# A change to a kernel

A Trainium2 kernel in Tile. Each change is traced through the code before it is run; then its result is given, and at the end why.

## The inputs

From the reference program:

~~~python
D_MODEL = 1024
BATCH = 1
SEQ = 256
DEPTH = 2
GRID_W = 64
CTX_LEN = 256
HEAD_DIM = 64
A_HEADS = 4
A_KV_HEADS = 2
A_BLOCK = 128
A_WINDOW = 128
ROPE_BASE = 10000.0
SSD_HEADS = 8
SSD_HEAD_DIM = 64
SSD_INNER = SSD_HEADS * SSD_HEAD_DIM
SSD_GROUPS = 2
SSD_STATE = 64
SSD_CONV = 5
SSD_CHUNK = 128
SSD_CONV_DIM = SSD_INNER + 2 * SSD_GROUPS * SSD_STATE
NA_HEADS = 4
NA_WIN_ROWS = 8
NA_WIN_COLS = 16
A_WIDTH = A_HEADS * HEAD_DIM
NA_WIDTH = NA_HEADS * HEAD_DIM
D_MIX = A_WIDTH + SSD_INNER + NA_WIDTH
A_IN = (A_HEADS + 2 * A_KV_HEADS) * HEAD_DIM
SSD_IN = SSD_INNER + SSD_CONV_DIM + 2 * SSD_HEADS
NA_IN = 3 * NA_WIDTH
N_IN = A_IN + SSD_IN + NA_IN
MOE_GROUPS = 4
MOE_EXPERTS = 8
MOE_TOPK = 2
D_EXPERT = 256
N_MOD = 6
RMS_EPS = 1e-6
NEG_INF = -1e30
kernel_name = 'hybrid_parallel_heads_diffusion_trunk'
F32 = jnp.float32
~~~

The reference program's inputs, by name, type and shape:

~~~text
x: float32 [1, 256, 1024]
c: float32 [1, 1024]
ctx: float32 [1, 256, 1024]
c_ctx: float32 [1024]
w_mod: float32 [2, 1024, 6144]
b_mod: float32 [2, 6144]
g_mix: float32 [2, 1024]
w_in: float32 [2, 1024, 2576]
attn_sink: float32 [2, 4]
ssd_conv_w: float32 [2, 5, 768]
ssd_conv_b: float32 [2, 768]
ssd_dt_bias: float32 [2, 2, 8]
ssd_a_log: float32 [2, 2, 8]
ssd_d: float32 [2, 8]
ssd_norm_g: float32 [2, 512]
na_rpb: float32 [2, 4, 15, 31]
w_out: float32 [2, 1024, 1024]
g_ffn: float32 [2, 1024]
w_router_group: float32 [2, 1024, 4]
b_router_group: float32 [2, 4]
w_router_expert: float32 [2, 1024, 32]
b_router_expert: float32 [2, 32]
w_exp_gate: float32 [2, 4, 8, 1024, 256]
w_exp_up: float32 [2, 4, 8, 1024, 256]
w_exp_down: float32 [2, 4, 8, 256, 1024]
g_final: float32 [1024]
~~~

## The kernel

This version passes the check below. Parts that the changes do not touch are left out, as marked.

~~~python
from contextlib import ExitStack
import concourse.bass as bass
import concourse.tile as tile
from concourse import mybir
from concourse._compat import with_exitstack
F32 = mybir.dt.float32
FR = mybir.dt.float32r
BF = mybir.dt.bfloat16
I32 = mybir.dt.int32
AF = mybir.ActivationFunctionType
ALU = mybir.AluOpType
AX = mybir.AxisListType
PSUM = bass.MemoryType.PSUM
DRAM = bass.MemoryType.DRAM
P = 128
D = 1024
KD = 8
EPS = 1e-6
BIGIDX = float(1 << 20)
SLOTS = 64
NEXP = 32
def _columns(*widths):
    out, n = {}, 0
    for name, w in widths:
        out[name] = (n, w)
        n += w
    return out, n
_CCOLS, NCC = _columns(("ident", 128), ("iota", 128), ("w4", 4), ("w8", 8), ("hlc", 12), ("sel", 2),
                      ("bm0", 16))
_MCOLS, NMC = _columns(("triLE", 128), ("triGE", 128), ("cos", 256), ("sin", 256), ("sf", 128), ("sb", 128),
# ... lines 31 to 33 left out
def backbone(ctx: ExitStack, tc, I, out, dbg=None):
    nc = tc.nc
    V, S, G, T = nc.vector, nc.scalar, nc.gpsimd, nc.tensor
    def dump(name, ap):
        if dbg is not None and name in dbg:
            nc.scalar.dma_start(dbg[name], ap)
    per = ctx.enter_context(tc.tile_pool(name="per", bufs=1))
    ring = ctx.enter_context(tc.tile_pool(name="ring", bufs=1))
    o1 = ctx.enter_context(tc.tile_pool(name="o1", bufs=1))
    psum = ctx.enter_context(tc.tile_pool(name="psum", bufs=1, space=PSUM))
    dram = ctx.enter_context(tc.tile_pool(name="dram", bufs=1, space=DRAM))
    BANKS = {"mm": 2, "sp": 2, "tp": 1, "ys": 1, "sd": 1, "mod": 1}
    def ps(tag, shape=(P, 512)):
        return psum.tile(list(shape), F32, tag=tag, name=tag, bufs=BANKS[tag])
    RING = {"w": 3, "x4": 4, "sp": 2, "xn": 1, "m": 1}
    NRING2 = (4, 5)
    def slot(tag, dtype=F32):
        return ring.tile([P, 2048], dtype, tag=tag, name=tag, bufs=RING[tag])
    def unit(src, tag="w", line=None):
        n = src.shape[-1]
        t = slot(tag)
        i_ = nc.sync.dma_start(t[:, :n], src)
        if line:
            line(i_)
        return t
    def bcast_row(tile_, src, eng=nc.scalar):
        eng.dma_start(tile_, bass.AP(tensor=src.tensor, offset=src.offset, ap=[[0, P]] + list(src.ap)[-1:]))
    class Line:
        def __init__(self):
            self.last = None
        def __call__(self, i_):
            if self.last is not None:
                tc.add_manual_dep(i_.ins, self.last.ins.name,
                                  mybir.DependencyInfo(mybir.DependencyClass.NoSync, mybir.DependencyReason.DATA),
                                  reason="order on an engine")
            self.last = i_
    def ordered(line, i_):
        if line:
            line(i_)
    x01 = [per.tile([P, 2, D], F32, name=f"x{i}") for i in range(2)]
    X = [x01[t // 2][:, t % 2] for t in range(4)]
    cst = per.tile([P, NCC], F32, name="cst")
    onesb = per.tile([P, P], BF, name="onesb")
    sbb = per.tile([P, P], BF, name="sbb")
    gmx = per.tile([P, 2, 2, KD], F32, name="gmx")
    ssx = per.tile([P, 4, 2], F32, name="ssx")
    nhalf = per.tile([P, 4], F32, name="nhalf")
    V.memset(nhalf, -0.5)
    V.memset(onesb, 1.0)
    def C(name):
        o, n = _CCOLS[name]
        return cst[:, o:o + n]
    ident = C("ident")
    modrow = dram.tile([2, 2, 4, D], F32, name="modrow")
    h2d = dram.tile([512, D], F32, name="h2d")
    MD = {}
    def mod_setup(pool, first):
        cc = pool.tile([P, KD, 32], F32, name="cc")
        bm = pool.tile([24, 512], F32, name="bm")
        cin = pool.tile([P, 3, KD, 2], F32, name="cin")
# ... lines 94 to 107 left out
        MD.update(cc=cc, bm=bm, pool=pool, m=slot("m"))
    mcols = {}
    def mod_gen(l, q):
        p = ps("mod")
# ... lines 112 to 124 left out
        msb = MD["pool"].tile([P, 512], F32, tag="msb", name="msb", bufs=1)
        V.tensor_copy(msb, p)
        mc = per.tile([P, 2, KD, 2], F32, name=f"mc{l}{q}")
        p = ps("mod", (P, 4, 4, 32))
# ... lines 129 to 132 left out
        if q != 1:
            ac = per.tile([P, KD, 2], F32, name=f"ac{l}{q}")
# ... lines 135 to 144 left out
    def chain(*gens):
        for g in gens:
            yield from g
    def row(l, j, m, tile_):
        bcast_row(tile_, modrow[l, j, m - 2], nc.sync)
    def rstd_of(pool, ss, n, cnt, line=None, dve_line=None):
        ms = pool.tile([P, cnt], F32, tag="ms", name="ms")
        rs = pool.tile([P, cnt], F32, tag="rs", name="rs")
        i_ = V.tensor_scalar(ms, ss, 1.0 / n, EPS, op0=ALU.mult, op1=ALU.add)
        if dve_line:
            dve_line(i_)
        i_ = G.tensor_tensor(rs, ms, nhalf[:, 0:cnt], op=ALU.pow)
        if line:
            line(i_)
        return rs
    def eight(n, dtype=F32):
        m = 2048 // n
        ts = [o1.tile([P, m, n], dtype, tag=tag, name=tag) for tag in (("oA", "oB") if m == 4 else ("oA",))]
        def at(k, cols=slice(0, n), n_=None):
            return ts[k // m][:, k % m if n_ is None else slice(k % m, k % m + n_), cols]
        return at
    ncopy = [0]
    def pcopy(dst, src):
        ncopy[0] += 1
        if ncopy[0] % 2:
            S.copy(dst, src)
        else:
            V.tensor_copy(dst, src)
    def squares(t, hv, bank="sp"):
        S.activation(ps(bank), X[t][:, hv * 512:(hv + 1) * 512], AF.Square, accum_out=ssx[:, t, hv:hv + 1])
    def split(w, n, eng=V):
        wh, wl = (a[:, :n] for a in slot("sp", FR).rearrange("p (a n) -> a p n", a=2))
        S.copy(wh, w)
        eng.tensor_tensor(wl, w, wh.bitcast(F32), op=ALU.subtract)
        return wh, wl
    def wunit(l, u):
        if (l, u) in pre:
            return pre.pop((l, u))
        return unit(I["win"][l, u], line=load_line if l else None)
    pre = {}
    def mixers(l):
        need_ctx = l == 0
        NTK = 512
        nq = NTK if need_ctx else 256
        with ExitStack() as es:
            big = es.enter_context(tc.tile_pool(name=f"abig{l}", bufs=1))
            tp = es.enter_context(tc.tile_pool(name=f"atmp{l}", bufs=1))
            sm = es.enter_context(tc.tile_pool(name=f"asm{l}", bufs=6))
            def s2(shape, name):
                return tp.tile([P] + shape, F32, tag="s2", name=name, bufs=6)
            def t4(shape, name, dtype=F32):
                return tp.tile([P] + shape, dtype, tag="t4", name=name, bufs=4)
            def t2(shape, name):
                return tp.tile([P] + shape, F32, tag="t2", name=name, bufs=5)
# ... lines 199 to 201 left out
            def fetch_slab(m):
                if m in (0, 4, 7):
                    t = big.tile([P, 6, NTK], F32, tag="xc", name="xc").rearrange("p k n -> p (k n)")[:, 0:2048]
                else:
                    t = MD["m"] if m in (2, 6) else slot("w" if m == 3 else "xn")
                nc.sync.dma_start(t, I["wmod"][0, 0, m])
                slabs.append(t)
# ... lines 209 to 219 left out
            cstm = big.tile([P, NMC0], F32, name="cstm")
            masks = big.tile([P, 4 * P], FR, name="masks")
            identb = big.tile([P, P], BF, name="identb")
            mb = big.tile([P, 2, P], BF, name="mb")
            if l == 0:
                V.tensor_copy(identb, ident)
            cw = big.tile([P, 6, 5], F32, name="cw")
            cb = big.tile([P, 6], F32, name="cb")
            dcol = big.tile([P, 4], F32, name="dcol")
            gcol = big.tile([P, 4], F32, name="gcol")
            dtb = big.tile([P, 16], F32, name="dtb")
            alg = big.tile([P, 16], F32, name="alg")
            snk = big.tile([P, 4], F32, name="snk")
# ... lines 233 to 249 left out
            def M_(name):
                o, n = _MCOLS[name]
                return cstm[:, o:o + n]
# ... lines 253 to 257 left out
            def xh(k, ts=slice(0, NTK), n=1):
                return xh_[k // 4][:, k % 4:k % 4 + n, ts]
            def xl(k, ts=slice(0, NTK), n=1):
                return xl_[k // 4][:, k % 4:k % 4 + n, ts]
            def modulate(k, n, s, x_, eng=V):
                seg = slice(s * 256, (s + 1) * 256)
                start_dve(V.tensor_copy(xh(k, seg, n), x_))
                eng.tensor_tensor(xl(k, seg, n), x_, xh(k, seg, n).bitcast(F32), op=ALU.subtract)
            def transposed(k2, s, xn):
                p = ps(("sp", "sp", "ys", "sd", "tp", "mod", "ys", "sd")[2 * k2 + s], (P, 2, 256))
                for kk in range(2):
                    for i in range(2):
                        k = k2 * 2 + kk
                        T.transpose(p[:, kk, i * P:(i + 1) * P], xn[i][:, k * P:(k + 1) * P], ident)
                return p
            class Tiles:
                def __init__(self, order):
                    self.order, self.w, self.ahead = list(order), {}, None
                    self.fetch()
                def fetch(self):
                    if not self.order:
                        self.ahead = None
                        return
                    u, ti = self.order.pop(0)
                    if u not in self.w:
                        self.w = {u: wunit(l, u)}
                    self.ahead = pre.pop((l, u, ti), None) or split(self.w[u][:, ti * 1024:(ti + 1) * 1024], 1024)
                def next(self, n=NTK):
                    wh, wl = (a.rearrange("p (k m) -> p k m", k=KD) for a in self.ahead)
                    self.fetch()
                    p = ps("mm")
                    for k in range(KD):
                        T.matmul(p[:, :n], wh[:, k], xh(k, slice(0, n))[:, 0], start=(k == 0), stop=False)
                        T.matmul(p[:, :n], wh[:, k], xl(k, slice(0, n))[:, 0], start=False, stop=False)
                        T.matmul(p[:, :n], wl[:, k], xh(k, slice(0, n))[:, 0], start=False, stop=(k == KD - 1))
                    return p
            parts = []
            def part(i):
                parts.append([a.rearrange("p (k m) -> p k m", k=2) for a in
                              split(w01[i // 2][:, (i % 2) * 1024:(i % 2 + 1) * 1024], 1024, G)])
            def main(k, tiles):
                wh, wl = (a[:, k % 2] for a in parts[k // 2])
                for c in tiles:
                    cs = slice(c * P, (c + 1) * P)
                    start_pe(T.matmul(acc[c], wh[:, cs], xh(k)[:, 0], start=(k == 0), stop=False))
                    start_pe(T.matmul(acc[c], wh[:, cs], xl(k)[:, 0], start=False, stop=False))
                    start_pe(T.matmul(acc[c], wl[:, cs], xh(k)[:, 0], start=False, stop=(k == KD - 1)))
            if l == 0:
                acc = [ps("mm"), ps("mm"), ps("sp"), ps("sp")]
# ... lines 307 to 317 left out
                s1 = sm.tile([P, 4], F32, tag="ss", name="s1")
# ... lines 319 to 321 left out
                mc = per.tile([P, 2, KD, 2], F32, name="mc00")
                ac = per.tile([P, KD, 2], F32, name="ac00")
                bc = mc[:, 0]
                bm0 = C("bm0").rearrange("p (j k) -> p j k", j=2)
                def product(m):
                    w = slabs[m].rearrange("p (k n) -> p k n", k=KD)
                    p = ps("mod")
                    for k in range(KD):
                        g = slice(32 * (k % 4), 32 * (k % 4) + 32)
                        start_pe(T.matmul(p[g, 0:256], MD["cc"][:, k, :], w[:, k], start=(k < 4), stop=(k >= 4)))
                    t = s2([2, P], "mrow")
                    start_dve(V.tensor_copy(t.rearrange("p j n -> p (j n)"), p[:, 0:256]))
                    return t
                def columns(m, t):
                    p = ps("sd")
# ... lines 337 to 384 left out
            else:
# ... lines 386 to 389 left out
                s1 = sm.tile([P, 4], F32, tag="ss", name="s1")
# ... lines 391 to 414 left out
                def part(i):
                    w = ws[i // 2][:, (i % 2) * 2 * n:(i % 2 + 1) * 2 * n]
                    return [a.rearrange("p (k m) -> p k m", k=2) for a in split(w, 2 * n)]
# ... lines 418 to 436 left out
            xc = big.tile([P, 6, NTK], F32, tag="xc", name="xc")
# ... lines 438 to 457 left out
            vt = big.tile([P, 4, 384], F32, name="vt")
            dt = big.tile([P, 4, 16], F32, name="dt")
# ... lines 460 to 467 left out
            ab = sm.tile([P, 4, 16], F32, tag="sp0", name="ab", bufs=1)
            ee = sm.tile([P, 4, 16], F32, tag="sp1", name="ee", bufs=1)
            e2 = sm.tile([P, 4, 16], F32, tag="sp2", name="e2", bufs=1)
            q = sm.tile([P, 4, 16], F32, tag="sp3", name="q", bufs=1)
# ... lines 472 to 485 left out
            avh = big.tile([P, 4, 16], FR, name="avh")
            avl = big.tile([P, 4, 16], FR, name="avl")
# ... lines 488 to 490 left out
            p = ps("sd")
# ... lines 492 to 494 left out
            wd = big.tile([P, 2, 4, 8], F32, name="wd")
            tot = big.tile([P, 4, 2, 4], F32, name="tot")
# ... lines 497 to 502 left out
            Bn = big.tile([P, 4, P], F32, name="Bn")
            for t in range(4):
                p = ps("sd", (P, 4, P))
# ... lines 506 to 508 left out
            pB = ps("sd", (P, 4, P))
# ... lines 510 to 513 left out
            def state(t, d):
                xd = s2([8, 64], "xd")
                for g in range(2):
                    V.tensor_tensor(xd[:, 4 * g:4 * g + 4], xnat[:, t].rearrange("p (c g n) -> p g c n", c=4, g=2)[:, g],
                                    wd[:, d, t, 4 * g:4 * g + 4, None].to_broadcast([P, 4, 64]), op=ALU.mult)
                p = ps("sd")
                for g in range(2):
                    T.matmul(p[64 * g:64 * g + 64, 0:256], Bn[:, t, 64 * g:64 * g + 64],
                             xd[:, 4 * g:4 * g + 4, :].rearrange("p h n -> p (h n)"), start=True, stop=True)
                return p[:, 0:256].rearrange("p (h n) -> p h n", h=4)
            prev = {}
            def advance(st0, t, d, st, name):
                o = big.tile([P, 4, 64], F32, name=name)
                V.tensor_tensor(o, st0, tot[:, t, d, :, None].to_broadcast([P, 4, 64]), op=ALU.mult)
                V.tensor_tensor(o, o, st, op=ALU.add)
                return o
            cf = big.tile([P, 4, 64], F32, name="cf")
            V.tensor_copy(cf, state(2, 0))
            cbk = big.tile([P, 4, 64], F32, name="cbk")
# ... lines 533 to 540 left out
            def ssd_chunk(t):
                tok = slice(t * P, (t + 1) * P)
                M = {}
# ... lines 544 to 555 left out
                    p = ps("sd", (P, 4, P))
# ... lines 557 to 564 left out
                for g in range(2):
                    rows = slice(64 * g, 64 * g + 64)
                    p = ps("sd", (P, 4, P))
# ... lines 568 to 570 left out
                    E = s2([4, P], "E")
# ... lines 572 to 578 left out
                    pc = ps("sd")
# ... lines 580 to 583 left out
                psY = ps("ys", (P, 4, P))
# ... lines 585 to 597 left out
            def silu_half(dst, p, n):
                zh = s2([512], "zh")
                S.activation(zh[:, :n], p[:, :n], AF.Copy, scale=0.5)
                th = s2([512], "zt")
                S.activation(th[:, :n], p[:, :n], AF.Tanh, scale=0.5)
                V.scalar_tensor_tensor(dst, th[:, :n], 1.0, zh[:, :n], op0=ALU.add, op1=ALU.mult)
            def z_tile(i, p):
                silu_half(oT(2 + i), p, NTK)
            def natural(u, post):
                ws = [wunit(l, u), wunit(l, u + 1)]
                outs = [ps("mm"), ps("mm")]
# ... lines 609 to 618 left out
            def z_post(y, p):
                silu_half(y, p, 512)
                return [oT(2, n_=4)]
            def q_post(y, p):
                S.activation(y, p, AF.Copy, scale=0.125)
                return [oT(0, n_=2), oT(6, n_=2)]
            def ssd_gate(s):
                seg = slice(s * 256, (s + 1) * 256)
                pn = ps("sd")
# ... lines 628 to 639 left out
                pb = ps("sd")
# ... lines 641 to 646 left out
            def rope(x_):
                sh = s2([256], "sh")
                V.stream_shuffle(sh, x_, [i ^ 16 for i in range(32)])
                V.tensor_tensor(sh, sh, M_("sin"), op=ALU.mult)
                V.tensor_tensor(x_, x_, M_("cos"), op=ALU.mult)
                V.tensor_tensor(x_, x_, sh, op=ALU.add)
            def attn_pair(kT, seg, voff, oidx, sinks=None, wmask=False, bias=None):
# ... lines 654 to 656 left out
                PT = [t4([4, 256], "PT") for _ in range(2)]
                for qb in range(2):
# ... lines 659 to 662 left out
                        sp = ps("sp")
# ... lines 664 to 666 left out
                    for hf in range(2):
# ... lines 668 to 673 left out
                        mx = sm.tile([P, 1], F32, tag="mx", name="mx")
# ... lines 675 to 680 left out
                        l_ = sm.tile([P, 1], F32, tag="l", name="l_")
                        S.activation(pr[:, :n], sp[:, :n], AF.Exp, bias=mx, accum_out=l_)
                        if sinks is not None:
                            es_ = sm.tile([P, 1], F32, tag="es", name="es_")
# ... lines 685 to 698 left out
            kA = big.tile([P, NTK], F32, name="kA")
            kN = big.tile([P, 2, NTK], F32, name="kN")
# ... lines 701 to 703 left out
            def attn_A(i):
                attn_pair(kA, 0, (0, 64), i, sinks=(i, 2 + i), wmask=True)
                if need_ctx:
                    attn_pair(kA, 1, (0, 64), i, sinks=(i, 2 + i))
            def attn_N(i):
                nb = []
                for hf in range(2):
                    b_ = t2([2, 256], "nb")
                    nc.scalar.dma_start(b_, I["nab"][l, 2 * i + hf])
                    nb.append(b_)
                vo = (128 + 128 * i, 128 + 128 * i + 64)
                attn_pair(kN[:, i], 0, vo, 6 + i, bias=nb)
                if need_ctx:
                    attn_pair(kN[:, i], 1, vo, 6 + i)
            def q_tile(i, p):
                S.activation(oT(i), p, AF.Copy, scale=0.125)
            if need_ctx:
                tl = Tiles([(5, 0), (5, 1), (6, 0), (6, 1), (7, 0), (7, 1), (8, 0), (8, 1), (9, 0), (9, 1), (10, 0)])
                def tile_():
                    p = tl.next()
                    mods(l, 2)
                    return p
# ... lines 726 to 730 left out
                rope(oT(1, slice(0, 256)))
                S.copy(kN[:, 0], tile_())
                attn_A(0)
                attn_A(1)
                q_tile(6, tile_())
                q_tile(7, tile_())
                S.copy(kN[:, 1], tile_())
                attn_N(0)
                for i in range(4):
# ... lines 740 to 743 left out
            else:
                tl = Tiles([(5, 0), (5, 1), (6, 0)])
                S.copy(kA, tl.next())
                rope(kA[:, 0:256])
                S.copy(kN[:, 0], tl.next())
                S.copy(kN[:, 1], tl.next())
                mods(l, 4)
                natural(7, q_post)
                mods(l, 4)
                rope(oT(0, slice(0, 256)))
                rope(oT(1, slice(0, 256)))
                attn_A(0)
                mods(l, 6)
# ... lines 757 to 764 left out
            for k in range(KD):
                dump(f"oT{l}{k}", oT(k))
        return oT
    def projection_and_experts(l, oT):
        nt = 4 if l == 0 else 2
        nj = 2 if l == 0 else 1
        with ExitStack() as es:
            big = es.enter_context(tc.tile_pool(name=f"bbig{l}", bufs=1))
            tmp = es.enter_context(tc.tile_pool(name=f"btmp{l}", bufs=1))
            sm = es.enter_context(tc.tile_pool(name=f"bsm{l}", bufs=2))
            rt = es.enter_context(tc.tile_pool(name=f"brt{l}", bufs=1))
            ring2 = es.enter_context(tc.tile_pool(name=f"ring2{l}", bufs=1))
            def ta(shape, name, dtype=F32):
                return tmp.tile([P] + shape, dtype, tag="ta", name=name, bufs=2)
            def ab(name):
                return tmp.tile([P, D], F32, tag="ab", name=name, bufs=2)
            def tmp8(tag):
                return tmp.tile([P, 2048], F32, tag=tag, name=tag)
            def spare(dtype=F32):
                return slot("m" if l == 0 else "x4", dtype)
            R2 = NRING2[l]
            more = [] if l == 0 else ["x1"]
            if l == 0:
                first_turn = ["sp"] + 4 * ["x4"] + ["m"] + R2 * ["w2"] + 3 * ["w"] + ["sp", "oB", "xn", "ab8", "tb"]
            else:
                first_turn = ["sp"] + 4 * ["x4"] + ["m", "tb"] + R2 * ["w2"] + more + 3 * ["w"] + ["sp", "oB", "xn"]
            rest_turn = 4 * ["x4"] + ["xn"] + R2 * ["w2"] + ([] if l == 0 else ["oB"] + 2 * ["sp"] + ["m"] + more)
            early = {0: "g2", 2: "tb", 3: "ta"} if l == 0 else {3: "ta"}
            c_ = [c for c in [*range(88), *range(90, 94), 88, 89, 94, 95] if c not in early]
            turn = {c: first_turn[j % len(first_turn)] for j, c in enumerate(c_)}
            turn.update(early)
            fetched, extra = {}, [0]
            fetch_line = Line()
            route_line = Line()
            def eunit(c, rest=False, eng=nc.sync, part=None, line=None):
                if c in fetched:
                    return fetched.pop(c)
                p_, i, e = c // 6, c % 6 // 2, c % 2
                src = I["wexp"][l, p_ + 16 * e, i]
                if rest:
                    tag = rest_turn[extra[0] % len(rest_turn)]
                    extra[0] += 1
                else:
                    tag = turn[c]
                line = fetch_line if eng is G else line
                if tag == "ta":
                    hs = [ta([D], "w4") for _ in range(2)]
                    for h in range(2):
                        ordered(line, eng.dma_start(hs[h], src[:, h * D:(h + 1) * D]))
                    return hs
                if tag in RING:
                    t = slot(tag)
                elif tag == "x1":
                    t = x01[1].rearrange("p t n -> p (t n)")
                elif tag == "oB":
                    t = o1.tile([P, 2048], F32, tag="oB", name="oB")
                elif tag in ("tb", "ab8"):
                    t = tmp8(tag)
                elif tag == "g2":
                    t = big.tile([P, 2048], F32, tag="g2", name="g2")
                else:
                    t = ring2.tile([P, 2048], F32, tag="w2", name="w2", bufs=R2)
                if part:
                    part.append((t, src))
                else:
                    ordered(line, eng.dma_start(t, src))
                return [t[:, h * D:(h + 1) * D] for h in range(2)]
            def prefetch(*cs, line=None):
                for c in cs:
                    fetched[c] = eunit(c, line=line)
            wo = [unit(I["wout"][l, i], "w" if i < 3 else "sp").rearrange("p (k n) -> p k n", k=4) for i in range(4)]
            gr = slot("xn").rearrange("p (j n) -> p j n", j=2)
            for j in range(nj):
                row(l, j, 2, gr[:, j])
            prefetch(*((0, 1, *range(4, 9)) if l == 0 else (0, 1, 2, *range(4, 8))))
            wr = sm.tile([P, KD, 36], F32, tag="selg", name="wr", bufs=1)
            nc.sync.dma_start(wr, I["wr"][l])
            br = big.tile([P, 36], F32, name="br")
            bcast_row(br, I["br"][l], nc.sync)
            iotk = big.tile([P, P], F32, name="iotk")
            bcast_row(iotk, I["iotk"], nc.sync)
            on_pe = l == 1
            a2, b2 = [], []
            if not on_pe:
                gf = ta([D], "gf")
                bcast_row(gf, I["gffn"][l], nc.sync)
            for j in range(0 if on_pe else nj):
                a_, b_ = (ab("a2"), ab("b2")) if j == 0 else [tmp8("ab8").rearrange("p (i n) -> p i n", i=2)] * 2
                if j:
                    a_, b_ = a_[:, 0], b_[:, 1]
                row(l, j, 4, a_)
                row(l, j, 3, b_)
                V.scalar_tensor_tensor(a_, a_, 1.0, gf, op0=ALU.add, op1=ALU.mult)
                a2.append(a_)
                b2.append(b_)
            prefetch(*range(9, 13) if l == 0 else range(8, 14))
            wra, lb = [], []
            for j in range(nj):
# ... lines 863 to 866 left out
                l_ = big.tile([P, 36], F32, name=f"lb{j}")
                V.tensor_tensor(l_, p[:, 0:36], br, op=ALU.add)
                w_ = wr if j == nj - 1 else big.tile([P, KD, 36], F32, name=f"wra{j}")
# ... lines 870 to 872 left out
            def rtile(shape, name, dtype=F32):
                return rt.tile([P] + shape, dtype, name=name)
            hlc = C("hlc").rearrange("p (t c) -> p t c", t=4)
            L = rtile([nt, 36], "L")
# ... lines 877 to 880 left out
            O2 = sm.tile([P, nt, 2, 32], F32, tag="hT", name="O2", bufs=1)
# ... lines 882 to 884 left out
            if on_pe:
                SV = rtile([nt, 16], "SV")
                h2h = big.tile([P, nt, D], FR, name="h2h")
                h2l = big.tile([P, nt, D], FR, tag="h2l", name="h2l")
# ... lines 889 to 894 left out
            def over(x_, *shape):
                return x_.to_broadcast([P] + list(shape))
            def small(shape, name):
                return sm.tile([P] + shape, F32, tag=name, name=name, bufs=1)
            def first_max(src, w, shape, m_, o_, name):
                c_ = small(shape[:2], name)
                wb = over(C(w)[:, None, None, :], *shape)
                V.tensor_reduce(m_, src, axis=AX.X, op=ALU.max)
                V.tensor_tensor(o_, src, over(m_[:, :, :, None], *shape), op=ALU.is_equal)
                V.tensor_tensor(o_, o_, wb, op=ALU.mult)
                V.tensor_reduce(c_, o_, axis=AX.X, op=ALU.max)
                V.tensor_tensor(o_, wb, over(c_[:, :, :, None], *shape), op=ALU.is_equal)
            def route(t0, t1):
                n = t1 - t0
                ts = slice(t0, t1)
                le = L[:, ts, 4:36].rearrange("p t (g e) -> p t g e", g=4)
                os_ = [O2[:, ts, k].rearrange("p t (g e) -> p t g e", g=4) for k in range(2)]
                sel = sm.tile([P, 256], F32, tag="hg", name="sel", bufs=1)[:, 0:32 * n]
                sel = sel.rearrange("p (t g e) -> p t g e", t=n, g=4)
                first_max(le, "w8", [n, 4, 8], m1[:, ts], os_[0], "c1")
                V.scalar_tensor_tensor(sel, os_[0], -1e30, le, op0=ALU.mult, op1=ALU.add)
                first_max(sel, "w8", [n, 4, 8], m2[:, ts], os_[1], "c2")
                first_max(L[:, ts, None, 0:4], "w4", [n, 1, 4], gmax[:, ts], gone[:, ts], "cg")
                for o_ in os_:
                    V.tensor_tensor(o_, o_, over(gone[:, ts].rearrange("p t o g -> p t g o"), n, 4, 8), op=ALU.mult)
                V.tensor_tensor(Mb[:, ts], O2[:, ts, 0], O2[:, ts, 1], op=ALU.add)
            def rank(t0, t1, line=None):
                n = t1 - t0
                ts = slice(t0, t1)
                pp = ps("ys")[:, 0:32 * n].rearrange("p (t e) -> p t e", t=n)
                T.matmul(pp, onesb, base[:, ts], start=True, stop=False)
                for t in range(t0, t1):
                    for t_ in range(t + 1):
                        T.matmul(pp[:, t - t0], sbb if t_ == t else onesb, Mb[:, t_, :],
                                 start=False, stop=(t == t1 - 1 and t_ == t))
                ordered(line, V.tensor_tensor(O16[:, ts], O2[:, ts, :, 0:16], O2[:, ts, :, 16:32], op=ALU.add))
                for k in range(2):
                    ordered(line, V.tensor_tensor(Bc[:, k, ts], over(O16[:, ts, k, None, :], n, 3, 16),
                                                  over(hlc[:, ts, :, None], n, 3, 16), op=ALU.mult))
                ordered(line, V.tensor_tensor(O2[:, ts], O2[:, ts], over(pp[:, :, None, :], n, 2, 32), op=ALU.mult))
                ordered(line, V.tensor_reduce(pos[:, ts], O2[:, ts], axis=AX.X, op=ALU.add))
            def table(A_, t0, t1, line=None):
                n = t1 - t0
                ts = slice(t0, t1)
                for k in range(2):
                    ordered(line, V.tensor_tensor(A_[:, k, ts], over(C("iota")[:, None, :], n, P),
                                                  over(pos[:, ts, k:k + 1], n, P), op=ALU.is_equal))
                if on_pe:
                    sv = small([n, 16], "sv")
                    V.tensor_tensor(SV[:, ts], O16[:, ts, 0], over(pos[:, ts, 0:1], n, 16), op=ALU.mult)
                    V.tensor_tensor(sv, O16[:, ts, 1], over(pos[:, ts, 1:2], n, 16), op=ALU.mult)
                    V.tensor_tensor(SV[:, ts], SV[:, ts], sv, op=ALU.add)
            def slots(A_, src, dst, bank):
                p = ps(bank)
                for t in range(nt):
                    for k in range(2):
                        T.matmul(p[:, 0:48], A_[:, k, t], src[:, k, t].rearrange("p c n -> p (c n)"),
                                 start=(k == 0 and t == 0), stop=(k == 1 and t == nt - 1))
                V.tensor_reduce(dst, p[:, 0:48].rearrange("p (c n) -> p n c", c=3), axis=AX.X, op=ALU.add)
            def weights():
                ge, gs, e2 = small([nt, 4], "ge"), small([nt, 1], "gs"), small([nt, 1], "e2")
                route_line(V.tensor_tensor(m2, m2, m1, op=ALU.subtract))
                V.tensor_tensor(ge, L[:, :, 0:4], over(gmax, nt, 4), op=ALU.subtract)
                V.tensor_tensor(m2, m2, gone[:, :, 0], op=ALU.mult)
                S.activation(ge, ge, AF.Exp)
                V.tensor_reduce(e2, m2[:, :, None, :], axis=AX.X, op=ALU.add)
                S.activation(e2, e2, AF.Exp)
                V.tensor_reduce(gs, ge[:, :, None, :], axis=AX.X, op=ALU.add)
                V.scalar_tensor_tensor(gs, e2, 1.0, gs, op0=ALU.add, op1=ALU.mult)
                V.reciprocal(wk[:, :, 0:1], gs)
                V.tensor_tensor(wk[:, :, 1:2], wk[:, :, 0:1], e2, op=ALU.mult)
                wr_ = small([nt, 2], "wr_")
                V.tensor_copy(wp[:, :, 0], wk)
                V.tensor_tensor(wr_, wk, wp[:, :, 0], op=ALU.subtract)
                V.tensor_copy(wp[:, :, 1], wr_)
                V.tensor_tensor(wr_, wr_, wp[:, :, 1], op=ALU.subtract)
                V.tensor_copy(wp[:, :, 2], wr_)
                for k in range(2):
                    V.tensor_tensor(Bw[:, k], over(O16[:, :, k, None, :], nt, 3, 16),
                                    over(wp[:, :, :, k:k + 1], nt, 3, 16), op=ALU.mult)
            def project(t, hv, line=None):
                cs = slice(hv * 512, (hv + 1) * 512)
                p = ps("mm")
                for k in range(KD):
                    T.matmul(p, oT(k, slice(t * P, (t + 1) * P)), wo[2 * hv + k // 4][:, k % 4, :],
                             start=(k == 0), stop=(k == KD - 1))
                ordered(line, V.tensor_tensor(p, p, gr[:, t // 2, cs], op=ALU.mult))
                ordered(line, V.tensor_tensor(X[t][:, cs], X[t][:, cs], p, op=ALU.add))
                squares(t, hv, "mod")
            for t in range(nt):
                project(t, 0)
            prefetch(*((13, 14) if l == 0 else (14, 15)))
            if not on_pe:
                h2b = tmp8("tb").rearrange("p (i n) -> p i n", i=2)
            A1 = sm.tile([P, 2, nt, P], BF, tag="st", name="A1", bufs=1)
            for t in range(nt):
                last = t == nt - 1
                j = t // 2
                line = Line() if last else None
                xT = ta([KD, P], "xT")
                if not on_pe:
                    h2 = ab("h2") if last else h2b[:, t % 2]
                    if last:
                        G.tensor_tensor(h2[:, 0:512], X[t][:, 0:512], a2[j][:, 0:512], op=ALU.mult)
                def transposed(k4):
                    p = ps("sp", (P, 4, P))
                    for k in range(4):
                        T.transpose(p[:, k, :], X[t][:, (k4 * 4 + k) * P:(k4 * 4 + k + 1) * P], ident)
                    return p
                if last:
                    if not on_pe:
                        prefetch(2, line=load_line)
                    route(0, t)
                S.copy(xT[:, 0:4, :], transposed(0))
                project(t, 1, line)
                if last:
                    if not on_pe:
                        prefetch(15, line=load_line)
                    rank(0, t, line)
                pl = ps("tp")
                def logits(ks):
                    for k in ks:
                        T.matmul(pl[:, 0:36], xT[:, k, :], wra[j][:, k, :], start=(k == 0), stop=(k == KD - 1))
                logits(range(4))
                p = transposed(1)
                ordered(line, V.tensor_copy(xT[:, 4:6, :], p[:, 0:2]))
                S.copy(xT[:, 6:8, :], p[:, 2:4])
                logits(range(4, KD))
                if last and not on_pe:
                    prefetch(3, line=load_line)
                if last:
                    xg1 = o1.tile([P, 2, D], F32, tag="oA", name="xg_")
                s1 = sm.tile([P, 1], F32, tag="s1", name="s1")
                ordered(line, V.tensor_tensor(s1, ssx[:, t, 0:1], ssx[:, t, 1:2], op=ALU.add))
                if last and not on_pe:
                    G.tensor_tensor(h2[:, 512:D], X[t][:, 512:D], a2[j][:, 512:D], op=ALU.mult)
                rs = rstd_of(sm, s1, D, 1, dve_line=line)
                if last:
                    table(A1, 0, t, line)
                    if not on_pe:
                        line(V.scalar_tensor_tensor(h2[:, 0:512], h2[:, 0:512], rs, b2[j][:, 0:512], op0=ALU.mult,
                                                    op1=ALU.add))
                        S.activation(h2[:, 512:D], h2[:, 512:D], AF.Copy, scale=rs)
                        G.tensor_tensor(h2[:, 512:D], h2[:, 512:D], b2[j][:, 512:D], op=ALU.add)
                ordered(line, V.scalar_tensor_tensor(L[:, t, :], pl[:, 0:36], rs, lb[j], op0=ALU.mult, op1=ALU.add))
                if last:
                    route(t, nt)
                    rank(t, nt)
                    table(A1, t, nt)
                if on_pe:
                    S.activation(h2h[:, t], X[t], AF.Copy, scale=rs)
                    if last:
                        xr = xg1[:, 0]
                        S.activation(xr, X[t], AF.Copy, scale=rs)
                        G.tensor_tensor(h2l[:, t], xr, h2h[:, t].bitcast(F32), op=ALU.subtract)
                    else:
                        V.scalar_tensor_tensor(h2l[:, t], X[t], rs, h2h[:, t].bitcast(F32), op0=ALU.mult,
                                               op1=ALU.subtract)
                else:
                    for hv in range(2):
                        cs = slice(hv * 512, (hv + 1) * 512)
                        if not last:
                            V.scalar_tensor_tensor(h2[:, cs], X[t][:, cs], rs, a2[j][:, cs], op0=ALU.mult, op1=ALU.mult)
                            G.tensor_tensor(h2[:, cs], h2[:, cs], b2[j][:, cs], op=ALU.add)
                        i_ = (nc.sync if last else nc.scalar).dma_start(h2d[t * P:(t + 1) * P, cs], h2[:, cs])
                        if last:
                            load_line(i_)
            for i in range(2):
                dump(f"xa{l}{i}", x01[i])
# ... lines 1064 to 1069 left out
            if l == 0:
                prefetch(16, line=load_line)
            else:
                prefetch(3)
            g2 = []
            def rows_g2():
                t = big.tile([P, 2 * D if l == 0 else D], F32, tag="g2", name="g2")
                for j in range(nj):
                    g2.append(t[:, j * D:(j + 1) * D])
                    row(l, j, 5, g2[j])
            if l:
                rows_g2()
            def tokens(t):
                if not on_pe:
                    for i in range(2):
                        G.memset(t[:, i, :], 0.0)
                return t
            tokens(xg1)
            def fetch_tokens(xg_, itok, p_):
                if p_ < 16:
                    fetch_line(G.indirect_dma_start(xg_[:, p_ % 2, :], None, h2d[0:nt * P, :],
                                                    bass.IndirectOffsetOnAxis(ap=itok[:, p_:p_ + 1], axis=0),
                                                    bounds_check=nt * P - 1, oob_is_err=False))
            def moe_round(first):
                A_, xg_ = A1, xg1
                if not (first or on_pe):
                    xg_ = tokens(slot("m").rearrange("p (i n) -> p i n", i=2))
                if not first:
                    A_ = sm.tile([P, 2, nt, P], BF, tag="st", name="A_", bufs=1)
                    table(A_, 0, nt)
                tokv = sm.tile([P, 16], F32, tag="tokv", name="tokv")
                slots(A_, Bc, tokv, "ys")
                if not on_pe:
                    itok = sm.tile([P, 16], I32, tag="itok", name="itok")
                    i_ = V.tensor_scalar_add(itok, tokv, BIGIDX)
                    if first:
                        route_line(i_)
                    for p_ in range(2):
                        fetch_tokens(xg_, itok, p_)
                    if first:
                        fetched.update({c: eunit(c, eng=G) for c in (17, 18)})
                if first:
                    weights()
                tokt = sm.tile([P, nt, 16], F32, tag="tokt", name="tokt")
                for t in range(nt):
                    V.tensor_scalar_add(tokt[:, t], tokv, -float(t * P))
                wsl = sm.tile([P, 16], F32, tag="wsl", name="wsl")
                slots(A_, Bw, wsl, "sd")
                if nj == 2:
                    isx = sm.tile([P, 16], F32, tag="isx", name="isx")
                    isc = sm.tile([P, 16], F32, tag="isc", name="isc")
# ... lines 1121 to 1128 left out
                def gather_pe(q):
                    a_, b_ = mcols[l, 1, "a"], mcols[l, 1, "b"]
                    sel = sm.tile([P, nt, 2, P], FR, tag="selg", name="sel_", bufs=1)
                    for t in range(nt):
# ... lines 1133 to 1136 left out
                    for k2 in range(4):
                        pq = ps("sp", (P, 2, 2 * P))
# ... lines 1139 to 1144 left out
                        k = 2 * k2
                        S.activation(xT[:, k], pq[:, 0], AF.Identity, bias=b_[:, k, 0:1], scale=a_[:, k, 0:1])
                        k = 2 * k2 + 1
                        V.tensor_scalar(xT[:, k], pq[:, 1], a_[:, k, 0:1], b_[:, k, 0:1], op0=ALU.mult, op1=ALU.add)
                    return [xT[:, :, 0:P], xT[:, :, P:2 * P]]
                def gather_dma(p_):
                    xT = ab("xT").rearrange("p (k n) -> p k n", k=KD)
                    for k4 in range(2):
                        pq = ps("sp", (P, 4, P))
                        for k in range(4):
                            kk = k4 * 4 + k
                            behind(T.transpose(pq[:, k, :], xg_[:, p_ % 2, kk * P:(kk + 1) * P], ident))
                        pcopy(xT[:, k4 * 4:k4 * 4 + 4, :], pq)
                    fetch_tokens(xg_, itok, p_ + 2)
                    return xT
                def gate_up(ph, xT, ws, ks):
                    for k in ks:
                        for e in range(2):
                            behind(T.matmul(ph[64 * e:64 * e + 64, :], xT[:, k, 64 * e:64 * e + 64],
                                            ws[e][k // 4][k % 4 // 2][:, k % 2 * 512:k % 2 * 512 + 512],
                                            start=(k == 0), stop=(k == KD - 1)))
                def silu_up(ph):
                    hg = sm.tile([P, 256], F32, tag="hg", name="hg", bufs=1)
                    S.activation(hg, ph[:, 0:256], AF.Tanh, scale=0.5)
                    V.scalar_tensor_tensor(hg, hg, 1.0, ph[:, 0:256], op0=ALU.add, op1=ALU.mult)
                    V.scalar_tensor_tensor(hg, hg, 0.5, ph[:, 256:512], op0=ALU.mult, op1=ALU.mult)
                    return hg
                def gate_rows(p_):
                    if nj == 1:
                        return g2[0]
                    gs_ = ab("gs_")
                    S.activation(gs_, g2[1], AF.Copy, scale=isc[:, p_:p_ + 1])
                    V.scalar_tensor_tensor(gs_, g2[0], isx[:, p_:p_ + 1], gs_, op0=ALU.mult, op1=ALU.add)
                    return gs_
                def hidden(hg):
                    pq = ps("mm", (P, 2, P))
                    for f in range(2):
                        behind(T.transpose(pq[:, f, :], hg[:, f * P:(f + 1) * P], ident))
                    hT_ = sm.tile([P, 2, P], F32, tag="hT", name="hT_", bufs=1)
                    S.copy(hT_, pq)
                    return hT_
                def down(hT_, ws, pys=None, hvs=range(2)):
                    pys = pys or [ps("ys"), ps("sd")]
                    for hv, f, e in [(hv, f, e) for hv in hvs for f in range(2) for e in range(2)]:
                        behind(T.matmul(pys[hv][64 * e:64 * e + 64, :], hT_[:, f, 64 * e:64 * e + 64],
                                        ws[e][2][f][:, hv * 512:hv * 512 + 512],
                                        start=(f == 0), stop=(f == 1)))
                    return pys
                def outputs(p_, pys, gs_, last):
                    yo = None
                    if last:
                        yh = spare(FR)
                        yh, yl = yh[:, 0:D], yh[:, D:2 * D]
                        if on_pe:
                            yo = spare()
                        st_ = (spare(FR) if on_pe else ring2.tile([P, 2048], FR, tag="w2", name="st_", bufs=R2))
                        st_ = st_[:, 0:nt * P]
                    else:
                        yh, yl = (ta([D], n_, FR) for n_ in ("yh", "yl"))
                        st_ = sm.tile([P, nt * P], FR, tag="st", name="st_", bufs=1)
                    for hv, py in enumerate(pys):
                        cs = slice(hv * 512, (hv + 1) * 512)
                        if yo is not None and hv:
                            V.scalar_tensor_tensor(yo[:, cs], py, wsl[:, p_:p_ + 1], gs_[:, cs], op0=ALU.mult,
                                                   op1=ALU.mult)
                            continue
                        V.scalar_tensor_tensor(py, py, wsl[:, p_:p_ + 1], gs_[:, cs], op0=ALU.mult, op1=ALU.mult)
                        S.copy(yh[:, cs], py)
                        V.tensor_tensor(yl[:, cs], py, yh[:, cs].bitcast(F32), op=ALU.subtract)
                    V.tensor_tensor(st_.rearrange("p (t n) -> p t n", t=nt), over(iotk[:, None, :], nt, P),
                                    over(tokt[:, :, p_:p_ + 1], nt, P), op=ALU.is_equal)
                    return yh, yl, st_, yo
                def opened(y, tv, banks):
                    yh, yl, st_, _ = y
                    part = {}
                    for (t, hv), bank in zip(tv, banks):
                        cs = slice(hv * 512, (hv + 1) * 512)
                        st = st_[:, t * P:(t + 1) * P]
                        pa = part[t, hv] = ps(bank)
                        behind(T.matmul(pa, st, yh[:, cs], start=True, stop=False))
                        behind(T.matmul(pa, st, yl[:, cs], start=False, stop=False))
                    return part
# ... lines 1227 to 1246 left out
                def gather(p_):
                    if p_ in xTs or p_ > 15:
                        return
                    if on_pe:
                        xTs[p_], xTs[p_ + 1] = gather_pe(p_ // 2)
                    else:
                        xTs[p_] = gather_dma(p_)
# ... lines 1254 to 1256 left out
                def fetch(p_, ws, parts, part=None):
                    for i in parts:
                        for e in range(2):
                            ws[e].append(eunit(p_ * 6 + i * 2 + e, not first, part=part))
                def start(p_):
                    ws = [[], []]
                    fetch(p_, ws, range(3 if p_ < 14 else 2))
                    return ps("mm"), ws
# ... lines 1265 to 1320 left out
            def final_norm():
# ... lines 1322 to 1326 left out
                for t in range(2):
                    s1 = sm.tile([P, 1], F32, tag="s1", name="s1")
# ... lines 1329 to 1356 left out
    def mload(l, q):
        for k in range(KD):
            for h in range(2):
                t = MD["m"][:, h * 1024:(h + 1) * 1024]
                nc.sync.dma_start(t, I["wmod"][l, q, k, :, h * 1024:(h + 1) * 1024])
                yield t
    rest = [chain(*(mod_gen(l, q) for l, q in lq))
            for lq in (((0, 1), (0, 2), (1, 0)), ((1, 1), (1, 2)))]
    start_pe, start_dve, start_act, start_pool, load_line = (Line() for _ in range(5))
    def mods(l, n):
        for _ in range(n):
            next(rest[l], None)
    for l in range(2):
        oT = mixers(l)
# ... lines 1371 to 1374 left out
    def put(name, a):
        t, (o, n) = (c, _CCOLS[name]) if name in _CCOLS else (m, _MCOLS[name])
        t[:, o:o + n] = a
# ... lines 1378 to 1403 left out
        tok = tt * P + np.arange(P)
# ... lines 1405 to 1409 left out
def _pack(inputs):
# ... lines 1411 to 1414 left out
    L = 2
# ... lines 1416 to 1429 left out
    def hcols(base, h):
        return np.arange(base + 64 * h, base + 64 * h + 64)
    def pair(base, a, b):
        return np.concatenate([hcols(base, a), hcols(base, b)])
    perm = np.concatenate([pair(0, i, 4 + i) for i in range(4)])
    xs = [X0 + perm[128 * i:128 * (i + 1)] for i in range(4)]
    BC = [np.arange(X0 + 512, X0 + 640), np.arange(X0 + 640, X0 + 768)]
# ... lines 1437 to 1444 left out
    def put_tiles(l, u, tiles):
        for i, cols in enumerate(tiles):
            wi[l, u, :, i * 1024:(i + 1) * 1024] = w[l][:, cols].reshape(KD, P, P).transpose(1, 0, 2).reshape(P, 1024)
    def put_natural(l, u, cols):
        n = len(cols)
        for h in range(2):
            wi[l, u + h, :, :4 * n] = w[l][h * 512:(h + 1) * 512, cols].reshape(4, P, n).transpose(1, 0, 2).reshape(P, 4 * n)
# ... lines 1452 to 1496 left out
def kernel(**inputs):
# ... lines 1498 to 1503 left out
    arrays, I = {}, {}
    for name, a in _pack(inputs).items():
        arrays[f"in_{name}_dram"] = a
        I[name] = nc.dram_tensor(f"in_{name}_dram", a.shape, _mybir.dt.from_np(a.dtype), kind="ExternalInput").ap()
    out = nc.dram_tensor("out_0_dram", (1, 256, D), _mybir.dt.from_np(_np.dtype("float32")), kind="ExternalOutput").ap()
# ... lines 1509 to 1513 left out
~~~

## The check

Each version is built for the chip and then run in the instruction-level simulator with its race detector on. The run must end, and the outputs must be finite and agree with the reference within bounds. A version can fail by a data race, a semaphore race, a deadlock, NaN or inf, wrong values, a read of memory that it has not written, or a refusal by the build. The simulator fills memory that was never written with NaN and refuses most reads of bytes that still belong to an earlier tile. Tile gives a tile its slot at its first write; tiles of one tag take their slots in the order in which the code first writes them, while other ready work may be reordered; a deadlock over slots is found when the kernel is built. The race detector takes semaphore waits and drains, with what follows from them, as order. Queue order serves between TensorE's matmuls and transposes, except in the row-tile case below; on another engine it does not order a compute instruction's write after an earlier compute instruction's read, whatever the distance. It also counts as data races, when nothing orders them, two engines on one PSUM bank and 32-partition quadrant, reads included; two matmuls from different row tiles of one tiling mode into one bank and quadrant; and two Pool instructions in which different Q7 cores both read or both write the same 16 partitions, the cores being counted from each operand's start partition. A wait on an engine's compute instruction covers its earlier compute instructions. Most reads of SBUF or PSUM bytes last written under another tensor's name are refused, padding included.

## Change 1, to the kernel above

~~~diff
--- before.py
+++ after.py
@@ -836,7 +836,8 @@
             gr = slot("xn").rearrange("p (j n) -> p j n", j=2)
             for j in range(nj):
                 row(l, j, 2, gr[:, j])
-            prefetch(*((0, 1, *range(4, 9)) if l == 0 else (0, 1, 2, *range(4, 8))))
+            chunk = [slot("x4", FR).rearrange("p (a n) -> p a n", a=4) for _ in range(2)]
+            prefetch(0, 1, 2, 4, 5, *((8,) if l == 0 else ()))
             wr = sm.tile([P, KD, 36], F32, tag="selg", name="wr", bufs=1)
             nc.sync.dma_start(wr, I["wr"][l])
             br = big.tile([P, 36], F32, name="br")
@@ -972,20 +973,33 @@
                 for k in range(2):
                     V.tensor_tensor(Bw[:, k], over(O16[:, :, k, None, :], nt, 3, 16),
                                     over(wp[:, :, :, k:k + 1], nt, 3, 16), op=ALU.mult)
-            def project(t, hv, line=None):
+            def project(t, hv, line=None, p=None):
                 cs = slice(hv * 512, (hv + 1) * 512)
-                p = ps("mm")
-                for k in range(KD):
-                    T.matmul(p, oT(k, slice(t * P, (t + 1) * P)), wo[2 * hv + k // 4][:, k % 4, :],
-                             start=(k == 0), stop=(k == KD - 1))
+                if p is None:
+                    p = ps("mm")
+                    for k in range(KD):
+                        T.matmul(p, oT(k, slice(t * P, (t + 1) * P)), wo[2 * hv + k // 4][:, k % 4, :],
+                                 start=(k == 0), stop=(k == KD - 1))
                 ordered(line, V.tensor_tensor(p, p, gr[:, t // 2, cs], op=ALU.mult))
                 ordered(line, V.tensor_tensor(X[t][:, cs], X[t][:, cs], p, op=ALU.add))
                 squares(t, hv, "mod")
+            acc = [ps(b) for b in ("mm", "mm", "ys", "mod")[:nt]]
+            for i, k in enumerate((0, 1, 6, 2, 3, 4, 5, 7)):
+                w, o = wo[k // 4][:, k % 4], oT(k)
+                wh, wl, oh, ol = (chunk[i % 2][:, a_, :n_] for a_, n_ in enumerate((512, 512, nt * P, nt * P)))
+                S.copy(wh, w)
+                V.tensor_tensor(wl, w, wh.bitcast(F32), op=ALU.subtract)
+                S.copy(oh, o)
+                V.tensor_tensor(ol, o, oh.bitcast(F32), op=ALU.subtract)
+                for t in range(nt):
+                    tok = slice(t * P, (t + 1) * P)
+                    T.matmul(acc[t], oh[:, tok], wh, start=(i == 0), stop=False)
+                    T.matmul(acc[t], oh[:, tok], wl, start=False, stop=False)
+                    T.matmul(acc[t], ol[:, tok], wh, start=False, stop=(i == KD - 1))
             for t in range(nt):
-                project(t, 0)
+                project(t, 0, p=acc[t])
+            prefetch(6, 7)
             prefetch(*((13, 14) if l == 0 else (14, 15)))
-            if not on_pe:
-                h2b = tmp8("tb").rearrange("p (i n) -> p i n", i=2)
             A1 = sm.tile([P, 2, nt, P], BF, tag="st", name="A1", bufs=1)
             for t in range(nt):
                 last = t == nt - 1
@@ -993,7 +1007,7 @@
                 line = Line() if last else None
                 xT = ta([KD, P], "xT")
                 if not on_pe:
-                    h2 = ab("h2") if last else h2b[:, t % 2]
+                    h2 = (ab if last else ta)(*([] if last else [[D]]), "h2")
                     if last:
                         G.tensor_tensor(h2[:, 0:512], X[t][:, 0:512], a2[j][:, 0:512], op=ALU.mult)
                 def transposed(k4):
@@ -1002,14 +1016,12 @@
                         T.transpose(p[:, k, :], X[t][:, (k4 * 4 + k) * P:(k4 * 4 + k + 1) * P], ident)
                     return p
                 if last:
-                    if not on_pe:
-                        prefetch(2, line=load_line)
                     route(0, t)
                 S.copy(xT[:, 0:4, :], transposed(0))
                 project(t, 1, line)
                 if last:
                     if not on_pe:
-                        prefetch(15, line=load_line)
+                        prefetch(15, 18, line=load_line)
                     rank(0, t, line)
                 pl = ps("tp")
                 def logits(ks):
@@ -1107,7 +1119,7 @@
                     for p_ in range(2):
                         fetch_tokens(xg_, itok, p_)
                     if first:
-                        fetched.update({c: eunit(c, eng=G) for c in (17, 18)})
+                        fetched.update({c: eunit(c, eng=G) for c in (17, 19)})
                 if first:
                     weights()
                 tokt = sm.tile([P, nt, 16], F32, tag="tokt", name="tokt")
~~~

### Trace

1. The diff hunk by hunk.
- Hunk 1: two `chunk` tiles of tag `x4` (FR, viewed [P, 4, 512]). The early prefetch shrinks to 0, 1, 2, 4, 5, plus 8 when `l == 0`.
- Hunk 2: `project` gains an argument `p`. `acc` takes banks "mm", "mm", "ys", "mod" (the first `nt`). A loop over eight k splits `wo` and `oT` into `chunk` and issues FR matmuls. `prefetch(6, 7)` follows. `h2b` in `tb` goes.
- Hunk 3: for tiles that are not last, `h2` moves to tag `ta` (2 buffers).
- Hunk 4: `prefetch(2, ...)` in the last tile goes; unit 18 joins 15.
- Hunk 5: the Pool queue fetches 17 and 19 instead of 17 and 18.

2. The tags of the units at l = 0. `early` is {0: g2, 2: tb, 3: ta}, so `c_` begins 1, 4, 5, 6, 7, 8. `first_turn` is sp, x4 four times, m, w2 four times, w three times, sp, oB, xn, ab8, tb. So 1 is sp; 4, 5, 6, 7 are x4; 8 is m; 9 to 12 are w2; 13, 14, 15 are w; 16 is sp; 17 is oB; 18 is xn; 19 is ab8; 20 is tb.

3. Are there x4 slots for the chunks at l = 0? `RING` gives "x4": 4. A tile gets its slot at its first write, so the `slot("x4", FR)` calls reserve nothing. The first writes in code order are the DMAs of 4 and 5, then `S.copy(wh, w)` into chunk 0 and chunk 1, then the DMAs of 6 and 7 after the loop. Two slots go to 4 and 5, two to the chunks. The chunks' last reader is the eighth trip's matmuls (chunk 1 at i = 7, chunk 0 at i = 6). They are then released and 6 and 7 take them. Those matmuls do not depend on 6 or 7. This closes for l = 0.

4. The same question at l = 1. There `early = {3: "ta"}` only, so `c_` begins 0, 1, 2, 4, 5, 6, 7. `first_turn` is `["sp"] + 4 * ["x4"] + ["m", "tb"] + R2 * ["w2"] + more + ...`. By index: j = 0 gives 0 → sp; j = 1 gives 1 → x4; j = 2 gives 2 → x4; j = 3 gives 4 → x4; j = 4 gives 5 → x4; then 6 → m and 7 → tb.
The new line calls `prefetch(0, 1, 2, 4, 5)` at l = 1. `eunit` reaches `if tag in RING: t = slot(tag)` and `eng.dma_start(t, src)` for 1, 2, 4 and 5. These are four first writes of tag x4, all ahead in the code of the chunks' first write. So all four slots are taken. The units withheld, 6 and 7, sit in m and tb at l = 1 and free no x4 slot.

5. When do 1, 2, 4 and 5 release? They are popped from `fetched` by `fetch` for pair 0 (p_ = c // 6 = 0): 1 is i = 0, e = 1; 2 is i = 1, e = 0; 4 and 5 are i = 2. Their readers are `gate_up` and `down` of pair 0. Those read xT from `gather_pe(0)`, at l = 1 built on `h2h` and `h2l`, which are written from `X[t]` after `project(t, 0, p=acc[t])` and `project(t, 1)`. The first `project` reads `acc[t]`, which only the new matmuls write, from `chunk`.
At l = 1, trip i = 0: `S.copy(wh, w)` into chunk 0 needs a fifth x4 slot. That needs a release of 1, 2, 4 or 5; that needs pair 0's matmuls; those need X after projection; that needs `acc`; that needs chunk 0. The cycle is closed.

6. Can reordering break it? Other ready work may move, but tiles of one tag are first written in the order of the code, so chunk 0 cannot go before unit 5's load. The DMAs into x4 wait only for the earlier x4 tiles of the previous phase, which do finish, so they do take the slots. `gather_pe` is partly left out, but its `sel` comes after routing and its input is the normed X on the printed lines, so the dependence does not rest on unseen lines. No schedule escapes.

7. PSUM at l = 0, briefly. `acc[3]` holds the one "mod" bank, and `squares(t, hv, "mod")` for t = 0 first-writes a new "mod" tile. It must wait for `acc[3]`'s last access, the multiply and add of `project(3, 0)`. Do those depend on the squares? They read `acc[3]`, `gr` and X[3] only; the squares write `ssx` and scratch. So the wait resolves. "ys" is next used by `rank`, after `project(2, 0)`. "mm" passes to `project(t, 1)` once the first two are read.

8. New operands. `S.copy` to an FR tile and the VectorE subtract match `split`. Both matmul operands are FR, 128 stationary columns and 512 moving columns, one bank. The view has 4 × 512 = 2048 elements. Slices of nt·P = 512 or 256 fit, and `oh` and `ol` are written before use on each trip. No new refusal shows.

9. Tag ta at l = 0. First writes run gf, xT0, h2 of t = 0, xT1, h2 of t = 1, xT2, h2 of t = 2, xT3, then the two halves of unit 3. xT(t+1) takes xT(t)'s slot after its logits; h2 takes the preceding h2's slot after its store. Each release depends on earlier tiles only. Closed.

10. Units 2, 15, 18 and 19. Unit 2 in tb no longer competes with `h2b`. 15 needs `wo[2]` and 18 needs `gr` in xn; both have their last reader in `project(3, 1)`, printed before that prefetch. 19 in ab8 waits for a2[1] and b2[1], last read for t = 3, and Pool's `h2` add with b2 precedes the fetch. 13 and 14 wait for `wo[0]` and `wo[1]`, which the new loop finishes reading.

11. Weighing. The slot cycle on x4 at l = 1 is certain on every schedule and is met while the kernel is being built, before any simulation. Nothing else found comes ahead of it. The forecast is that the build will report a deadlock over the x4 slots.

Verdict before the run: it deadlocks (chance of passing: 4 in 100).

### Result

The version deadlocked.

~~~text
DeadlockException: Deadlock detected!
Tile oB_9440 (needed by I-9441, InstDMACopy from kernel.py::830) is waiting for a slot of tag 'oB' (without tag= or offset=, a tile's tag is its name) of pool 'o1' (bufs=1); all of that tag's slots are held by oB_9098.
Tile x4_8475 (needed by I-8538, InstTensorCopy from kernel.py::990) is waiting for a slot of tag 'x4' (without tag= or offset=, a tile's tag is its name) of pool 'ring' (bufs=4); all of that tag's slots are held by x4_8479, x4_8481, x4_8483, x4_8485.
Tile w_8630 (needed by I-8631, InstDMACopy from kernel.py::830) is waiting for a slot of tag 'w' (without tag= or offset=, a tile's tag is its name) of pool 'ring' (bufs=3); all of that tag's slots are held by w_8465, w_8467, w_8469.
Tile sp_9059 (needed by I-9060, InstDMACopy from kernel.py::830) is waiting for a slot of tag 'sp' (without tag= or offset=, a tile's tag is its name) of pool 'ring' (bufs=2); all of that tag's slots are held by sp_8471, sp_8477.
Tile xn_9100 (needed by I-9101, InstDMACopy from kernel.py::830) is waiting for a slot of tag 'xn' (without tag= or offset=, a tile's tag is its name) of pool 'ring' (bufs=1); all of that tag's slots are held by xn_8473.
Tile ys_8784 (needed by I-8785, InstMatmult from kernel.py::926) is waiting for a slot of tag 'ys' (without tag= or offset=, a tile's tag is its name) of pool 'psum' (bufs=1); all of that tag's slots are held by ys_8723.
Tile m_9246 (needed by I-9247, InstDMACopy from kernel.py::830) is waiting for a slot of tag 'm' (without tag= or offset=, a tile's tag is its name) of pool 'ring' (bufs=1); all of that tag's slots are held by m_8626.
Tile tb_9248 (needed by I-9249, InstDMACopy from kernel.py::830) is waiting for a slot of tag 'tb' (without tag= or offset=, a tile's tag is its name) of pool 'btmp1' (bufs=1); all of that tag's slots are held by tb_8628.
[cut]
~~~

## Trying a fix

Steps 4 and 5 found it: x4_8475, needed by I-8538 at line 990, is chunk 0, and units 1, 2, 4 and 5 are holders x4_8479 to x4_8485. At l = 1 units 4 and 5 must follow the loop; 6 and 7 need no delay.

~~~diff
--- before.py
+++ after.py
@@ -838,5 +838,5 @@
                 row(l, j, 2, gr[:, j])
             chunk = [slot("x4", FR).rearrange("p (a n) -> p a n", a=4) for _ in range(2)]
-            prefetch(0, 1, 2, 4, 5, *((8,) if l == 0 else ()))
+            prefetch(0, 1, 2, *((4, 5, 8) if l == 0 else (6, 7)))
             wr = sm.tile([P, KD, 36], F32, tag="selg", name="wr", bufs=1)
             nc.sync.dma_start(wr, I["wr"][l])
@@ -999,5 +999,5 @@
             for t in range(nt):
                 project(t, 0, p=acc[t])
-            prefetch(6, 7)
+            prefetch(*((6, 7) if l == 0 else (4, 5)))
             prefetch(*((13, 14) if l == 0 else (14, 15)))
             A1 = sm.tile([P, 2, nt, P], BF, tag="st", name="A1", bufs=1)
~~~

At l = 1 units 1 and 2 take two x4 slots and the chunks the other two; units 4 and 5 then wait only for the chunks' last matmuls. Units 6 and 7 load into m and tb, as before the change. At l = 0 the order of loads is unchanged. The remaining risk is a second fault hidden by the failed build, in the new use of ys and mod for acc, in tag ta, or in the moved fetches of 18 and 19. Their printed dependences close, so a pass is likely. Chance of passing: 80 in 100.

The patched version passed the check.

The run confirms that the build now orders both layers and that the simulator, on this run, finds no race and no wrong value; the patched version was not run on a chip. The patch cures the fault. It gives up the early loads of units 4 and 5 at l = 1, which now follow the loop. The two edited lines were tested only together, and no other printed place needs the same mend.

## Why change 1 failed

The rule comes from the check's text: a tile gets its slot at its first write, and tiles of one tag are first written in the order of the code. So the `slot("x4", FR)` calls, printed ahead of the prefetch, reserve nothing. Before the change no scratch tile of this phase used `x4` ahead of pair 0: four units filled four slots, and nothing that the projection needed waited behind them.

On a chip. The build stops while the instructions are being ordered, so no program exists and nothing reaches a chip.

The trace in hindsight. The forecast was right. Steps 4 and 5 decided it, with the tag table worked out for l = 1 and not only for l = 0. Step 5's claim that pair 0's xT is "built on `h2h` and `h2l`" and step 6's "its input is the normed X" lean on `gather_pe`, which is partly left out; the deadlock fits them. The pool name `btmp1` agrees with steps 3 and 9, that l = 0 gets through the slot allocation. Step 9's list holds: at l = 0 tile t = 2 is not the last one, so its `h2` is also a `ta` tile, first written between xT2 and xT3. It takes the slot of the `h2` of t = 1, and the first half of unit 3 waits for its store; each release depends on earlier tiles only, so the step's conclusion stands. The failing build ran nothing of steps 7, 8 and 10 in the simulator. The patched version keeps `squares(t, hv, "mod")`, the split operands, and the new fetches of 15, 18 and 19 as the change wrote them, and it passed, which agrees with those steps.

To carry over. When new scratch tiles borrow a ring tag that prefetched units also use, work out the unit-to-tag table separately for every layer and count first writes in code order against the tag's buffers. If the prefetched holders leave fewer of those buffers than the scratch tiles need at once, and are released only by work that needs the scratch, the build deadlocks.
